# A change to a kernel

A Trainium2 kernel in raw Bass. Each change is traced through the code before it is run; then its result is given, and at the end why.

## The inputs

From the reference program:

~~~python
D_MODEL = 1024
BATCH = 1
SEQ = 256
DEPTH = 2
N_MEM = 256
D_MIX = D_MODEL
CONV_HEADS = 4
CONV_DIM = D_MIX // 4
CONV_WIDTH = 3
REC_HEADS = 4
REC_DIM = D_MIX // 2
REC_HEAD_DIM = REC_DIM // REC_HEADS
REC_EXPAND = 128
REC_FDIM = REC_HEADS * REC_EXPAND
CHUNK = 64
POOL_DIM = D_MIX - CONV_DIM - REC_DIM
POOL_WINDOWS = (2, 4, 8, 16)
POOL_GROUP = POOL_DIM // len(POOL_WINDOWS)
D_IN = 3 * CONV_DIM + 2 * REC_FDIM + 2 * REC_DIM + POOL_DIM
CA_HEADS = 4
CA_HEAD_DIM = D_MODEL // CA_HEADS
D_FF = 2816
ALPHA = (2.0 * DEPTH) ** 0.25
BETA = (8.0 * DEPTH) ** -0.25
LN_EPS = 1e-5
RMS_EPS = 1e-6
GRID_W = 64
CTX_LEN = 256
N_MIXERS = 2
N_HEADS = 8
N_KV_HEADS = 2
HEAD_DIM = D_MODEL // N_HEADS
KV_REP = N_HEADS // N_KV_HEADS
QKV_DIM = (N_HEADS + 2 * N_KV_HEADS) * HEAD_DIM
Q_BLOCK = 128
WINDOW = 128
ROPE_THETA = 10000.0
NEG_INF = -1e30
N_WINDOW_LAYERS = DEPTH // N_MIXERS
PEER_HEADS = 8
PEER_TOPK = 16
N_KEYS = 128
N_EXPERTS = N_KEYS * N_KEYS
PEER_QDIM = 256
def setup_inputs(seed=0):
    out = dict(first_inputs(seed))
    for name, value in second_inputs(seed + 1).items():
        if name != "x":
            out[name + "_2"] = value
    return out
def setup_inputs(seed=0):
    import zlib
    import numpy as np
    out = dict(_drawn_inputs(seed))
    spreads = {}
    factors = {'rec_norm_g': 8.0,
     'pool_scale': 7.025,
     'norm1_gain_2': 8.0,
     'norm2_gain_2': 4.326,
     'q_norm_gain_2': 8.0,
     'k_norm_gain_2': 8.0,
     'attn_sinks_2': 8.0}
    for name, (base, spread) in spreads.items():
        noise = np.random.default_rng([zlib.crc32(name.encode()), seed]).standard_normal(out[name].shape)
        drawn = base * np.exp(spread * noise) if base else spread * noise
        out[name] = __import__('jax').numpy.asarray(drawn.astype(out[name].dtype))
    for name, factor in factors.items():
        out[name] = (out[name] * factor).astype(out[name].dtype)
    return out
~~~

## The kernel

This version passes the check below. Parts that the changes do not touch are left out, as marked.

~~~python
from contextlib import ExitStack, contextmanager
import numpy as np
import concourse.bass as bass
from concourse import mybir
F32 = mybir.dt.float32
BF16 = mybir.dt.bfloat16
U32 = mybir.dt.uint32
U8 = mybir.dt.uint8
ALU = mybir.AluOpType
ACT = mybir.ActivationFunctionType
AX = mybir.AxisListType.X
P = 128
D = 1024
KT = D // P
T = 256
NB = T // P
# ... lines 17 to 29 left out
N_KEYS = 128
N_EXPERTS = N_KEYS * N_KEYS
PEER_H = 8
TOPK = 16
SLOTS = PEER_H * TOPK
LOWEST = -3.0e38
NEG = -1e30
WR = 4
# ... lines 38 to 43 stand in the diff
TURN_SLOTS = 2 * GR
FT_SLOTS = TURN_SLOTS // FT_STEP
HEAD_SLOTS = GR
# ... lines 47 to 49 left out
LATE_DOTS = SLOTS - FF_SLOTS - EARLY_DOTS - 8 * LEVEL_DOTS
MIX_SUMS = 8, 16, 16
assert sum(MIX_SUMS) + FF_SLOTS == SLOTS and LATE_DOTS % TURN_SLOTS == 0
CONSTS = dict(ident=128, mean_d=128, rot=128, cos=256, sin=256, rcount=512, restart=256,
              iota=16)
# ... lines 55 to 57 left out
    at, out = 0, {}
# ... lines 59 to 63 left out
class Lane:
    def __init__(self, eng, refills=()):
        self.eng, self.refills, self.loops, self.count = eng, refills, [], {}
    def begin(self, name):
        return 0 if name in self.refills else AHEAD.get(name, 0)
    def now(self, sem, back=0):
        v = self.count.setdefault(sem.name, self.begin(sem.name)) - back
        for reg, per in self.loops:
            if per.get(sem.name):
                v = reg * per[sem.name] + v
        return v
    def skip(self, sem, by):
        self.count[sem.name] = self.count.get(sem.name, self.begin(sem.name)) + by
    def next(self, sem, by=1):
        self.skip(sem, by)
        return self.now(sem)
    def adds(self, sem, by=1):
        self.skip(sem, by)
        return by
# ... lines 83 to 93 left out
def program(nc, a, out):
    with ExitStack() as ctx:
        def sems(names):
            return [ctx.enter_context(nc.semaphore(n)) for n in names.split()]
        (consts_in, window_in, vecs_in, masks_in, x_in, mem_in, ctx_in, subk_in) = sems(
            "consts_in window_in vecs_in masks_in x_in mem_in ctx_in subk_in")
        (chunk_done, gate_done, up_done, down_done) = sems(
            "chunk_done gate_done up_done down_done")
        (silu_done, hidden_done, resid_done, mean_done, centred_done, square_done, var_done, std_done,
         scaled_done, h_done) = sems(
            "silu_done hidden_done resid_done mean_done centred_done square_done var_done std_done "
            "scaled_done h_done")
        (layer_vecs, lb_max, lb_exp, eps_set, zeros_set) = sems(
            "layer_vecs lb_max lb_exp eps_set zeros_set")
        (z_done, f_done, log_done, decay_done, exp_done, qk_done, level_done, level_taken, o_done,
         o_square_done, o_ms_done, o_std_done) = sems(
            "z_done f_done log_done decay_done exp_done qk_done level_done level_taken o_done o_square_done "
            "o_ms_done o_std_done")
        (pooled_sums, pool_mm_done, pooled_done, conv_done, rec_done) = sems(
            "pooled_sums pool_mm_done pooled_done conv_done rec_done")
        (cs_done, cmax_done, cexp_done, cprob_done, cpt_done, cpt_taken, co_done, co_taken) = sems(
            "cs_done cmax_done cexp_done cprob_done cpt_done cpt_taken co_done co_taken")
        (c_silu, ada_taken, ada_done, mods_done, sq2_done, ms2_done, std2_done, norm2_done, mod2_done) = sems(
            "c_silu ada_taken ada_done mods_done sq2_done ms2_done std2_done norm2_done mod2_done")
        (qkv_taken, qk_sq_done, qk_ms_done, qk_std_done, rot_done, rot_taken, roped) = sems(
            "qkv_taken qk_sq_done qk_ms_done qk_std_done rot_done rot_taken roped")
        (s_done, s_max, sink_exp, s_exp, s_prob, pt_done, pt_taken, pv_done, pv_taken, x_added) = sems(
            "s_done s_max sink_exp s_exp s_prob pt_done pt_taken pv_done pv_taken x_added")
        (tm_done, tm_taken, pq_taken, sc_done, sc_taken, top_ready, top_exp, idx_done) = sems(
            "tm_done tm_taken pq_taken sc_done sc_taken top_ready top_exp idx_done")
        (idx_now_done, row_used, dots_done, gelu_done, pout_done, po_tm_done, x_final) = sems(
            "idx_now_done row_used dots_done gelu_done pout_done po_tm_done x_final")
        (pool_pause, dve_pause, dve_step, stored) = sems(
            "pool_pause dve_pause dve_step stored")
        weights_in = sems(" ".join(f"weights_{s}" for s in range(WR)))
        rows_in = sems(" ".join(f"rows_{s}" for s in range(GR)))
        ff_in = [sems(f"{part}_in_0 {part}_in_1") for part in ("gate", "up", "down")]
        ff_done = [gate_done, up_done, down_done]
        def sb(name, cols, dt=F32):
            return ctx.enter_context(nc.sbuf_tensor(name, [P, cols], dt))
        def view(tile, at, *dims):
            n = int(np.prod(dims))
            names = [f"d{i}" for i in range(len(dims))]
            if len(dims) == 1:
                return tile[:, at:at + n]
            return tile[:, at:at + n].rearrange(f"p ({' '.join(names)}) -> p {' '.join(names)}",
                                                **dict(zip(names[1:], dims[1:])))
# ... lines 141 to 145 left out
        h_tm = view(sb("h_tm", NB * D), 0, NB, D)
# ... lines 147 to 161 left out
        subk = view(sb("subk", L * 2 * N_KEYS), 0, L, 2, N_KEYS)
        mods = view(sb("mods", L * 48 * 2), 0, L, 48, 2)
        gains = view(sb("gains", L * 2 * 8 * 2), 0, L, 2, 8, 2)
        idx = view(sb("idx", NB * SLOTS, U32), 0, NB, SLOTS)
        idx_now = view(sb("idx_now", 2 * GR, U32), 0, 2, GR)
        gates = view(sb("gates", NB * SLOTS), 0, NB, SLOTS)
        dots = sb("dots", SLOTS)
        wts = sb("wts", SLOTS)
        stage = sb("stage", TURN_SLOTS)
        zeros = sb("zeros", 512, BF16)
        eps = sb("eps", 2)
        cond = sb("cond", 2 * KT)
        std = sb("std", T)
        stats = sb("stats", 64)
        lbs = sb("lbs", 32)
        arena = sb("arena", 19044)
# ... lines 178 to 180 left out
        ident, mean_d, rot = const("ident"), const("mean_d"), const("rot")
        cos, sin, restart, iota = const("cos"), const("sin"), const("restart"), const("iota")
# ... lines 183 to 207 left out
        silu = view(arena, 17444, 2, T)
        hidden = view(arena, 17956, 2, T)
        sq2 = view(arena, 0, KT, T)
        probs = [view(arena, at, REP, 2 * T) for at in (0, 13312)]
        over_sum = [view(arena, 15360 + 512 * i, REP, P) for i in range(2)]
        pscore = [view(arena, at, 2 * PEER_H, N_KEYS) for at in (0, 10240)]
        h2 = view(arena, 2048, KT, T)
        top_i = view(arena, 2048, 2 * PEER_H, TOPK)
        top_sc = [view(arena, 2304 + 128 * b, PEER_H, TOPK) for b in range(NB)]
        sel = [view(arena, 2560 + 128 * i, SLOTS) for i in range(6)]
        pos_u = arena[:, 3328:3712].bitcast(U32)
        qk_raw = view(arena, 4096, 10, T)
        qk_n = view(arena, 6656, 10, T)
        qk_r = view(arena, 9216, 10, T)
        pt = view(arena, 9216, 4, REP * P)
        o_t = view(arena, 11264, HEADS, T)
        pq_t = view(arena, 4096, 16, T)
        cand = view(arena, 8192, PEER_H, TOPK * TOPK)
        top_v = view(arena, 12288, 2 * PEER_H, TOPK)
        top_iu = arena[:, 12544:12800].bitcast(U32).rearrange("p (j k) -> p j k", k=TOPK)
        cand2 = view(arena, 12800, PEER_H, TOPK * TOPK)
        onehot = [view(arena, at, PEER_H, TOPK, TOPK) for at in (8192, 12800)]
        pscore2 = view(arena, 14848, 2 * PEER_H, N_KEYS)
        acc_second = [view(arena, 16896 + D * i, D) for i in range(2)]
        list_now = [arena[:, 14848:15360], arena[:, 15360:15872], arena[:, 15872:15936],
                    arena[:, 15936:16000].bitcast(U32)]
        ada_row = view(arena, 16896, 2, 512)
        ps_a = ctx.enter_context(nc.psum_tensor("ps_a", [P, 2048], F32))
        ps_b = ctx.enter_context(nc.psum_tensor("ps_b", [P, 1024], F32))
        ps_c = ctx.enter_context(nc.psum_tensor("ps_c", [P, 512], F32))
        ps_d = ctx.enter_context(nc.psum_tensor("ps_d", [P, 512], F32))
        acc_t = view(ps_a, 0, KT, T)
        block = ctx.enter_context(nc.Block())
        @block.sync
        def _(eng):
# ... lines 243 to 251 left out
            def chunk_loads(src, at, n):
                def load(s, row):
                    eng.wait_ge(chunk_done, sp.next(chunk_done))
                    eng.dma_start(wring[:, s, :], row).then_inc(weights_in[s], sp.adds(weights_in[s], 16))
                turns = n // WR
                per = {f"weights_{s}": 16 for s in range(WR)}
                if turns > 2:
                    with sp.loop(turns, chunk_done=WR, **per) as i:
                        for s in range(WR):
                            load(s, src[bass.ds(i * WR + (at + s), 1), :, :].rearrange("a p c -> (a p) c"))
                else:
                    for j in range(n):
                        load(j % WR, src[bass.ds(at + j, 1), :, :].rearrange("a p c -> (a p) c"))
            def ff_loads(tile, ft, part):
                eng.wait_ge(ff_done[part], sp.next(ff_done[part]))
# ... lines 267 to 272 stand in the diff
                                                                    down_done=FT_STEP)
            ff_layer = {k: 16 * FT for k in ff_per} | dict(gate_done=2 * FT, up_done=2 * FT, down_done=2 * FT)
            with sp.loop(L, chunk_done=MIX_CHUNKS, **{f"weights_{s}": 16 * MIX_CHUNKS // WR for s in range(WR)},
                         **ff_layer) as l:
                for w in range(2):
# ... lines 278 to 280 left out
                    if w == 0:
                        chunk_loads(a["mix_w"], l * MIX_CHUNKS, WR)
                    else:
                        chunk_loads(a["mix_w"], l * MIX_CHUNKS + (MIX_CHUNKS - WR), WR)
                    with sp.loop(FT_TURNS, **ff_turn) as i:
                        for ft in range(FT_STEP):
                            for part in range(3):
                                ff_loads(l * (2 * FT) + (w * FT + 2 + ft) + i * FT_STEP, ft, part)
# ... lines 289 to 298 stand in the diff
        @block.gpsimd
        def _(eng):
# ... lines 301 to 304 left out
            def gather(table, where):
                per = {f"rows_{s}": 32 for s in range(GR)}
                with po.loop(SLOTS // (2 * GR), row_used=2 * GR, idx_now_done=2, **per) as i:
                    for half in range(2):
                        eng.wait_ge(row_used, po.now(row_used, -1))
                        G.tensor_copy(
                            idx_now[:, half, :], where[:, bass.ds(i * (2 * GR) + half * GR, GR)]).then_inc(idx_now_done, po.adds(idx_now_done))
                        eng.wait_ge(idx_now_done, po.now(idx_now_done))
                        for s in range(GR):
                            eng.wait_ge(row_used, po.next(row_used))
                            pause()
                            G.indirect_dma_start(
                                rows[:, s, :], None, table,
                                bass.IndirectOffsetOnAxis(ap=idx_now[:, half, s:s + 1], axis=0)).then_inc(rows_in[s], po.adds(rows_in[s], 16))
            slots = dict(row_used=2 * SLOTS, idx_now_done=4 * SLOTS // (2 * GR),
                         **{f"rows_{s}": 64 * SLOTS // (2 * GR) for s in range(GR)})
            with po.loop(L, idx_done=1, **slots) as l:
                eng.wait_ge(idx_done, po.next(idx_done))
# ... lines 323 to 326 left out
            with po.loop(L, idx_done=NB, **{k: 2 * v for k, v in slots.items()}):
                for b in range(NB):
                    eng.wait_ge(idx_done, po.next(idx_done))
# ... lines 330 to 333 left out
        def _(eng):
            pe = Lane(eng)
            mm = nc.tensor.matmul
            def chunk(s):
                eng.wait_ge(weights_in[s], pe.next(weights_in[s], 16))
                return wring[:, s, :]
            def acc_groups(src, act_ready=None):
                for j in range(KT):
# ... lines 342 to 346 left out
                    ins.then_inc(chunk_done, pe.adds(chunk_done))
            def fm_group(c, bank, src, act_ready=None):
                for t in range(2):
                    w = chunk((c + t) % WR)
                    for k in range(KT):
                        if t == 0 and act_ready:
                            act_ready(k)
                        ins = mm(bank[:, t * T:(t + 1) * T], w[:, k * P:(k + 1) * P], src[:, k, :],
                                 start=k == 0, stop=k == KT - 1)
                    ins.then_inc(chunk_done, pe.adds(chunk_done))
# ... lines 357 to 412 left out
            def attention(blocks, windowed):
# ... lines 414 to 448 left out
                pe.skip(pt_taken, 2)
# ... lines 450 to 453 left out
            def peer_scores(l):
                rms()
# ... lines 456 to 474 stand in the diff
                    ins.then_inc(sc_done, pe.adds(sc_done))
                eng.wait_ge(sc_taken, pe.next(sc_taken))
            def finish():
                eng.wait_ge(pout_done, pe.next(pout_done, NB))
                for k in range(KT):
                    for b in range(NB):
                        ins = nc.tensor.transpose(acc_t[:, k, b * P:(b + 1) * P], h_tm[:, b, k * P:(k + 1) * P], ident)
                ins.then_inc(po_tm_done, pe.adds(po_tm_done))
            eng.sem_inc(chunk_done, AHEAD["chunk_done"])
# ... lines 484 to 654 left out
        def _(eng):
            ac = Lane(eng)
            def act(out, in_, func, **k):
                return nc.scalar.activation(out, in_, func, **k)
# ... lines 659 to 671 left out
            def qkv(l, groups, first_block):
                def deviation(g):
                    eng.wait_ge(qk_ms_done, ac.next(qk_ms_done))
                    act(view(arena, 9216 + 512 * g, 512), ps_a[:, (g % 2) * 512:(g % 2 + 1) * 512], ACT.Sqrt,
                        scale=D / P, bias=eps[:, 1:2]).then_inc(qk_std_done, ac.adds(qk_std_done))
                for n, g in enumerate(groups):
                    bank = ps_b[:, (g % 2) * 512:(g % 2 + 1) * 512]
                    gain = second[:, sc_["q_gain" if g < 4 else "k_gain"][0] + l:][:, 0:1]
                    eng.wait_ge(chunk_done, ac.next(chunk_done, 2))
                    act(view(arena, 9216 + 512 * g, 512), bank, ACT.Square).then_inc(qk_sq_done, ac.adds(qk_sq_done))
                    act(view(arena, 4096 + 512 * g, 512), bank, ACT.Copy, scale=gain).then_inc(
# ... lines 683 to 685 left out
                eng.wait_ge(chunk_done, ac.next(chunk_done, 2))
                act(view(vals_tile, first_block * T, 512), ps_b[:, 512:1024], ACT.Copy).then_inc(
                    qkv_taken, ac.adds(qkv_taken))
                deviation(groups[-1])
            def attention(blocks, sink):
# ... lines 691 to 700 left out
                for u in range(units):
# ... lines 702 to 704 left out
                    for j in blocks:
                        eng.wait_ge(pt_done, ac.next(pt_done))
                        act(pt[:, j, :], (ps_c, ps_d)[j % 2][:, :], ACT.Copy).then_inc(pt_taken, ac.adds(pt_taken))
# ... lines 708 to 710 left out
                    act(o_t[:, REP * g:REP * (g + 1), b * P:(b + 1) * P],
                        ps_b[:, (u % 2) * 512:(u % 2 + 1) * 512].rearrange("p (r t) -> p r t", t=P),
                        ACT.Copy).then_inc(pv_taken, ac.adds(pv_taken))
# ... lines 714 to 728 stand in the diff
                    ins.then_inc(sc_taken, ac.adds(sc_taken))
            def top_exps(b):
                eng.wait_ge(top_ready, ac.next(top_ready))
                act(top_sc[b], top_sc[b], ACT.Exp).then_inc(top_exp, ac.adds(top_exp))
            def ada():
                with ac.loop(ADA_CHUNKS // (2 * WR), chunk_done=2 * WR, ada_taken=2):
                    for half in range(2):
                        eng.wait_ge(chunk_done, ac.next(chunk_done, WR))
                        act(ada_row[0:2, half, :], ps_b[0:2, half * 512:(half + 1) * 512], ACT.Copy).then_inc(
# ... lines 738 to 758 left out
            def feed_forward():
                def tile(ft):
                    eng.wait_ge(up_done, ac.next(up_done))
                    act(
                        silu[:, ft % 2, :], ps_b[:, (ft % 2) * 512:(ft % 2) * 512 + T], ACT.Silu).then_inc(silu_done, ac.adds(silu_done))
# ... lines 764 to 877 left out
        def _(eng):
# ... lines 879 to 881 left out
            def bcast(ap, *shape):
                return ap.to_broadcast([P, *shape])
# ... lines 884 to 928 left out
            def attention(blocks, windowed):
                n = len(blocks) * P
                for u in range(NB * GROUPS):
# ... lines 932 to 944 left out
                    V.tensor_scalar(stats[:, 4:8], stats[:, 0:4], -1.0 if windowed else -SCALE, None,
                                    ALU.mult).then_inc(s_max, ve.adds(s_max))
# ... lines 947 to 949 left out
                    if windowed:
                        V.tensor_tensor(stats[:, 8:12], stats[:, 8:12], stats[:, 16:20], ALU.add).then_inc(
# ... lines 952 to 957 left out
                    V.tensor_tensor(over_sum[u % 2], bcast(ident.unsqueeze(1), REP, P),
                                    bcast(stats[:, 20:24].unsqueeze(2), REP, P), ALU.mult).then_inc(
                        s_prob, ve.adds(s_prob))
                ve.skip(pt_done, 2 * len(blocks))
            def gated_add(x, ps, l, part, who, added, ready=None):
                for k in range(KT):
                    if ready is not None and k % 2 == 0:
                        eng.wait_ge(ready, ve.next(ready, 2))
                    V.scalar_tensor_tensor(x[:, k, :], ps[:, k, :], mods[:, l, 24 * part + 16 + k, who:who + 1],
                                           x[:, k, :], ALU.mult, ALU.add).then_inc(added, ve.adds(added))
            def best_step(step, values, left, top, at):
                if step == 2:
                    return V.match_replace(left, top[:, 0:8], values, LOWEST)
                src, best = (values, slice(0, 8)) if step < 2 else (left, slice(8, 16))
                if step in (0, 3):
                    return V.max(top[:, best], src)
                return V.max_index(at[:, best], top[:, best], src)
            places = pos_u[:, 0:SLOTS].rearrange("p (h k) -> p h k", k=TOPK)
            key_lists = [(pscore[b], pscore2, top_v, top_iu) for b in range(NB)]
            sum_lists = [(cand, cand2, top_sc[b], places) for b in range(NB)]
            def sums_of_best():
                eng.wait_ge(dve_step, ve.now(dve_step))
                V.tensor_copy(top_i, top_iu).then_inc(dve_step, ve.adds(dve_step))
                halves = top_v.rearrange("p (h c) a -> p h c a", c=2)
                V.tensor_tensor(cand.rearrange("p h (a b) -> p h a b", b=TOPK),
                                bcast(halves[:, :, 0, :].unsqueeze(3), PEER_H, TOPK, TOPK),
                                bcast(halves[:, :, 1, :].unsqueeze(2), PEER_H, TOPK, TOPK),
                                ALU.add).then_inc(dve_step, ve.adds(dve_step))
                eng.wait_ge(dve_step, ve.now(dve_step))
            ID_PARTS = 5
            def expert_ids(l, b, part):
                ids = top_i.rearrange("p (h c) a -> p h c a", c=2)
                flat = [o.rearrange("p h k a -> p (h k) a") for o in onehot]
                eng.wait_ge(dve_step, ve.now(dve_step))
                if part == 0:
                    V.tensor_copy(stats[:, 0:8], top_sc[b][:, :, 0]).then_inc(dve_step, ve.adds(dve_step))
                    V.tensor_scalar(pos_u[:, SLOTS:2 * SLOTS], pos_u[:, 0:SLOTS], 4, None,
                                    ALU.logical_shift_right).then_inc(dve_step, ve.adds(dve_step))
                    V.tensor_scalar(pos_u[:, 2 * SLOTS:], pos_u[:, 0:SLOTS], 15, None,
                                    ALU.bitwise_and).then_inc(dve_step, ve.adds(dve_step))
                    eng.wait_ge(dve_step, ve.now(dve_step))
                    V.tensor_tensor(top_sc[b], top_sc[b], bcast(stats[:, 0:8].unsqueeze(2), PEER_H, TOPK),
                                    ALU.subtract).then_inc(top_ready, ve.adds(top_ready))
                    for c in range(2):
                        V.tensor_copy(sel[c], pos_u[:, (1 + c) * SLOTS:(2 + c) * SLOTS]).then_inc(
                            dve_step, ve.adds(dve_step))
                elif part == 1:
                    for c in range(2):
                        V.tensor_tensor(flat[c], bcast(sel[c].unsqueeze(2), SLOTS, TOPK),
                                        bcast(iota.unsqueeze(1), SLOTS, TOPK),
                                        ALU.is_equal).then_inc(dve_step, ve.adds(dve_step))
                elif part == 2:
                    for c in range(2):
                        V.tensor_tensor(onehot[c], onehot[c], bcast(ids[:, :, c, :].unsqueeze(2), PEER_H, TOPK, TOPK),
                                        ALU.mult).then_inc(dve_step, ve.adds(dve_step))
                elif part == 3:
                    for c in range(2):
                        V.tensor_reduce(sel[2 + c], flat[c], AX, ALU.add).then_inc(dve_step, ve.adds(dve_step))
                else:
                    V.tensor_scalar(sel[4], sel[2], float(N_KEYS), float(l * N_EXPERTS), ALU.mult,
                                    ALU.add).then_inc(dve_step, ve.adds(dve_step))
                    eng.wait_ge(dve_step, ve.now(dve_step))
                    V.tensor_tensor(sel[5], sel[4], sel[3], ALU.add).then_inc(dve_step, ve.adds(dve_step))
                    eng.wait_ge(dve_step, ve.now(dve_step))
                    V.tensor_copy(idx[:, b, :], sel[5]).then_inc(idx_done, ve.adds(idx_done))
            def top_experts(l, b):
                eng.wait_ge(sc_taken, ve.next(sc_taken))
                for step in range(5):
                    for j in range(2 * PEER_H):
                        best_step(step, *(v[:, j, :] for v in key_lists[b])).then_inc(dve_step, ve.adds(dve_step))
                    eng.wait_ge(dve_step, ve.now(dve_step))
                sums_of_best()
                for step in range(5):
                    for h in range(PEER_H):
                        best_step(step, *(v[:, h, :] for v in sum_lists[b])).then_inc(dve_step, ve.adds(dve_step))
                    eng.wait_ge(dve_step, ve.now(dve_step))
                for part in range(ID_PARTS):
                    expert_ids(l, b, part)
            def gate_experts(b):
                gate = gates[:, b, :].rearrange("p (h k) -> p h k", k=TOPK)
                eng.wait_ge(top_exp, ve.next(top_exp))
                V.tensor_reduce(stats[:, 8:16], top_sc[b], AX, ALU.add).then_inc(dve_step, ve.adds(dve_step))
# ... lines 1040 to 1042 left out
                V.tensor_tensor(gate, top_sc[b], bcast(stats[:, 16:24].unsqueeze(2), PEER_H, TOPK),
                                ALU.mult).then_inc(dve_step, ve.adds(dve_step))
# ... lines 1045 to 1081 left out
            def phase_end(summing, out, acc):
                eng.wait_ge(row_used, ve.now(row_used))
                if summing:
                    V.tensor_tensor(out, acc[0], acc[1], ALU.add).then_inc(pout_done, ve.adds(pout_done))
# ... lines 1086 to 1089 left out
            def weigh(gate):
                eng.wait_ge(gelu_done, ve.next(gelu_done))
                V.tensor_tensor(wts[:, :], wts[:, :], gate, ALU.mult).then_inc(dve_step, ve.adds(dve_step))
                eng.wait_ge(dve_step, ve.now(dve_step))
            per_turn = dict(row_used=TURN_SLOTS, dve_step=1, **{f"rows_{s}": 16 * TURN_SLOTS // GR for s in range(GR)})
            def plain_turns(summing, b, at):
                with ve.loop((SLOTS - at) // TURN_SLOTS, **per_turn) as i:
                    turn_begin(summing, i, at)
                    turn_slots(summing, h_tm[:, b, :], 0, TURN_SLOTS, acc_second)
                    turn_end(summing, i, at)
            def first_block_peer(l):
                h, half = h_tm[:, 0, :], SLOTS // 2
                turns = half // TURN_SLOTS
                eng.wait_ge(sc_taken, ve.next(sc_taken))
                for at, n, lists in ((0, 2 * PEER_H // turns, key_lists[1]), (half, PEER_H // turns, sum_lists[1])):
                    with ve.loop(turns, **per_turn | dict(dve_step=4 + 5 * n)) as i:
                        turn_begin(False, i, at)
                        now = [t[:, 0:n * c].rearrange("p (j k) -> p j k", j=n)
                               for t, c in zip(list_now, (512 // n, 512 // n, TOPK, TOPK))]
                        V.tensor_copy(now[0], lists[0][:, bass.ds(i * n, n), :]).then_inc(dve_step, ve.adds(dve_step))
                        for step in range(5):
                            eng.wait_ge(dve_step, ve.now(dve_step))
                            eng.sem_inc(dve_pause, 1)
                            for q in range(n):
                                best_step(step, *(t[:, q, :] for t in now)).then_inc(dve_step, ve.adds(dve_step))
# ... lines 1115 to 1146 left out
            eng.wait_ge(dve_step, ve.now(dve_step))
            V.memset(eps[:, 1:2], RMS_EPS).then_inc(eps_set, ve.adds(eps_set))
            eng.sem_inc(row_used, AHEAD["row_used"])
            eng.sem_inc(hidden_done, AHEAD["hidden_done"])
            eng.wait_ge(vecs_in, 32)
            eng.wait_ge(consts_in, 16)
            raw = [vec(first, fc, "lb", l * n_first, 4) for l in range(L)]
            V.tensor_tensor(lbs[:, 24:28], raw[0], raw[1], ALU.max).then_inc(dve_step, ve.adds(dve_step))
            eng.wait_ge(dve_step, ve.now(dve_step))
            V.tensor_tensor(lbs[:, 0:4], raw[0], lbs[:, 24:28], ALU.subtract).then_inc(dve_step, ve.adds(dve_step))
            eng.wait_ge(dve_step, ve.now(dve_step))
            V.tensor_tensor(lbs[:, 4:8], raw[1], lbs[:, 24:28], ALU.subtract).then_inc(lb_max, ve.adds(lb_max))
            eng.wait_ge(lb_exp, ve.next(lb_exp))
            V.tensor_tensor(lbs[:, 16:20], lbs[:, 8:12], lbs[:, 12:16], ALU.add).then_inc(dve_step, ve.adds(dve_step))
# ... lines 1161 to 1163 left out
            for l in range(L):
                V.tensor_tensor(
                    lbs[:, 4 * l:4 * l + 4], lbs[:, 8 + 4 * l:12 + 4 * l], lbs[:, 20:24], ALU.mult).then_inc(dve_step, ve.adds(dve_step))
            eng.wait_ge(dve_step, ve.now(dve_step))
            V.tensor_tensor(lbs[:, 8:12], lbs[:, 0:4], lbs[:, 4:8], ALU.add).then_inc(dve_step, ve.adds(dve_step))
# ... lines 1169 to 1172 left out
            for l in range(L):
                V.tensor_scalar(
                    vec(first, fc, "omlb", l * n_first, 4), raw[l], -1.0, 1.0, ALU.mult, ALU.add).then_inc(dve_step, ve.adds(dve_step))
# ... lines 1176 to 1178 left out
            ve.skip(chunk_done, QKV_CHUNKS)
            qk_norm(range(5), False, 0)
            attention([0, 1], False)
            def project_out(x, l, who):
                gated_add(x, acc_t, l, 0, who, x_added, chunk_done)
# ... lines 1184 to 1190 stand in the diff
                gate_experts(b)
            modulation(1)
            eng.wait_ge(dve_step, ve.now(dve_step))
            eng.wait_ge(idx_done, ve.now(idx_done))
# ... lines 1195 to 1202 left out
            def feed_forward(h, summing):
                at = SLOTS - FF_SLOTS if summing else 0
                def tile(ft):
# ... lines 1206 to 1208 left out
                    V.scalar_tensor_tensor(
                        hidden[:, ft % 2, :], ps_b[:, (ft % 2) * 512 + T:(ft % 2 + 1) * 512], 0.5, silu[:, ft % 2, :],
                        ALU.mult, ALU.mult).then_inc(hidden_done, ve.adds(hidden_done))
# ... lines 1212 to 1224 left out
            def layer_norm(wait=0):
                for j in range(4):
                    if wait == 2 or (wait and j == 0):
                        eng.wait_ge(chunk_done, ve.next(chunk_done, wait))
                    V.scalar_tensor_tensor(
                        resid[:, 2 * j:2 * j + 2, :], x_t[:, 2 * j:2 * j + 2, :], ALPHA, acc_t[:, 2 * j:2 * j + 2, :],
                        ALU.mult, ALU.add).then_inc(resid_done, ve.adds(resid_done))
                eng.wait_ge(mean_done, ve.next(mean_done))
                eng.wait_ge(resid_done, ve.now(resid_done))
                for j in range(4):
                    V.tensor_tensor(
                        resid[:, 2 * j:2 * j + 2, :], resid[:, 2 * j:2 * j + 2, :],
                        bcast(ps_c[:, 0:T].unsqueeze(1), 2, T), ALU.subtract).then_inc(centred_done, ve.adds(centred_done))
# ... lines 1238 to 1246 left out
            with ve.loop(L, chunk_done=MIX_CHUNKS, up_done=2 * FT, silu_done=2 * FT, down_done=2 * FT, hidden_done=2 * FT,
# ... lines 1248 to 1352 left out
                for g, dst in enumerate((pool_s[0], pool_s[1], pool_s[0], pool_s[1])):
                    t, half = g // 2, slice(64 * (g % 2), 64 * (g % 2) + 64)
# ... lines 1355 to 1367 left out
                V.tensor_tensor(dec[0], view(ps_a, 1024, REC_H, T), r, ALU.mult).then_inc(dve_step, ve.adds(dve_step))
# ... lines 1369 to 1386 left out
                for b in range(NB):
                    eng.wait_ge(cs_done, ve.next(cs_done))
                    mx, neg = stats[:, 48 + 4 * b:52 + 4 * b], stats[:, 24 + 4 * b:28 + 4 * b]
                    V.tensor_reduce(
                        mx, view(ps_a, b * 1024, CA_H, T), AX, ALU.max).then_inc(dve_step, ve.adds(dve_step))
                    eng.wait_ge(dve_step, ve.now(dve_step))
                    V.tensor_scalar(neg, mx, -CA_SCALE, None, ALU.mult).then_inc(cmax_done, ve.adds(cmax_done))
                for b in range(NB):
# ... lines 1395 to 1398 left out
                    V.tensor_tensor(
                        ca_e[b], ca_e[b], bcast(stats[:, 48 + 4 * b:52 + 4 * b].unsqueeze(2), CA_H, T), ALU.mult).then_inc(cprob_done, ve.adds(cprob_done))
# ... lines 1401 to 1406 left out
            for l in range(L):
# ... lines 1408 to 1411 left out
                ve.skip(chunk_done, QKV_CHUNKS)
                qk_norm(range(5), True, T)
                attention([0, 1, 2, 3], l == 1)
# ... lines 1415 to 1421 stand in the diff
                eng.wait_ge(po_tm_done, ve.next(po_tm_done))
                gated_add(x_t, acc_t, l, 1, 0, x_final)
                eng.wait_ge(x_final, ve.now(x_final))
DVE_STEPS = 74
def shape_constants():
# ... lines 1427 to 1435 left out
    half = P // 2
    inv = np.float32(10000.0) ** (-np.arange(0, half, 2, dtype=np.float32) / np.float32(half))
    place = np.stack([t // 64, t % 64]).astype(np.float32)
# ... lines 1439 to 1462 left out
    def act(v):
        return v.T.reshape(KT, P, T).transpose(1, 0, 2)
# ... lines 1465 to 1510 left out
~~~

## The check

Each version is built for the chip and then run in the instruction-level simulator with its race detector on. The run must end, and the outputs must be finite and agree with the reference within bounds. A version can fail by a data race, a semaphore race, a deadlock, NaN or inf, wrong values, a read of memory that it has not written, or a refusal by the build. The simulator fills memory that was never written with NaN and refuses most reads of bytes that still belong to an earlier tile.

## Change 1, to the kernel above

~~~diff
--- before.py
+++ after.py
@@ -38,6 +38,7 @@
 MIX_CHUNKS = 64
 ADA_CHUNKS, QKV_CHUNKS, WO_CHUNKS, PQ_CHUNKS = 48, 12, 8, 16
 SECOND_CHUNKS = ADA_CHUNKS + QKV_CHUNKS + WO_CHUNKS + PQ_CHUNKS
+PQ_AT = SECOND_CHUNKS - PQ_CHUNKS
 GR = 8
 FT_STEP = 4
 FT_TURNS = (FT - 2) // FT_STEP
@@ -267,6 +268,7 @@
                 eng.dma_start(
                     fw[:, ft % 2, part, :], a["ffn"][bass.ds(tile, 1), part, :, :].rearrange("a p c -> (a p) c")).then_inc(ff_in[part][ft % 2], sp.adds(ff_in[part][ft % 2], 16))
             chunk_loads(a["second_w"], 0, SECOND_CHUNKS)
+            chunk_loads(a["second_w"], PQ_AT, PQ_CHUNKS)
             chunk_loads(a["second_w"], SECOND_CHUNKS, ADA_CHUNKS)
             ff_per = {f"{n}_in_{s}": 16 for n in ("gate", "up", "down") for s in range(2)}
             ff_turn = {k: 16 * FT_STEP // 2 for k in ff_per} | dict(gate_done=FT_STEP, up_done=FT_STEP,
@@ -289,10 +291,12 @@
                     if w == 0:
                         chunk_loads(a["mix_w"], l * MIX_CHUNKS + WR, MIX_CHUNKS - 2 * WR)
             chunk_loads(a["second_w"], ADA_CHUNKS, SECOND_CHUNKS - ADA_CHUNKS)
+            chunk_loads(a["second_w"], PQ_AT, PQ_CHUNKS)
             chunk_loads(a["second_w"], SECOND_CHUNKS + ADA_CHUNKS + 8, 4)
             eng.wait_ge(chunk_done, sp.now(chunk_done))
             eng.dma_start(window, a["window"]).then_inc(window_in, 16)
             chunk_loads(a["second_w"], SECOND_CHUNKS + ADA_CHUNKS, SECOND_CHUNKS - ADA_CHUNKS)
+            chunk_loads(a["second_w"], SECOND_CHUNKS + PQ_AT, PQ_CHUNKS)
             eng.wait_ge(x_final, sp.next(x_final, 3 * KT))
             eng.dma_start(out, x_t).then_inc(stored, 16)
             eng.wait_ge(stored, 16)
@@ -456,19 +460,25 @@
                 for k in range(KT):
                     eng.wait_ge(mod2_done, pe.next(mod2_done))
                 for b in range(NB):
-                    for k in range(KT):
-                        ins = nc.tensor.transpose(ps_a[:, b * D + k * P:b * D + (k + 1) * P],
-                                                  h2[:, k, b * P:(b + 1) * P], ident)
-                ins.then_inc(tm_done, pe.adds(tm_done))
-                for g in range(8):
-                    if g >= 2:
-                        eng.wait_ge(pq_taken, pe.next(pq_taken))
-                    fm_group(2 * g, ps_b[:, (g % 2) * 512:(g % 2 + 1) * 512], h2)
-                eng.wait_ge(pq_taken, pe.next(pq_taken, 2))
-                eng.wait_ge(tm_taken, pe.next(tm_taken))
-                for b in range(NB):
+                    for g in range(PQ_CHUNKS // WR):
+                        if g >= 2:
+                            eng.wait_ge(pq_taken, pe.next(pq_taken))
+                        for t in range(WR):
+                            w = chunk(t)
+                            for k in range(KT):
+                                ins = mm(ps_b[:, (g % 2) * 512 + t * P:(g % 2) * 512 + (t + 1) * P],
+                                         w[:, k * P:(k + 1) * P], h2[:, k, b * P:(b + 1) * P],
+                                         start=k == 0, stop=k == KT - 1)
+                            ins.then_inc(chunk_done, pe.adds(chunk_done))
+                    eng.wait_ge(pq_taken, pe.next(pq_taken, 2))
                     if b:
                         eng.wait_ge(sc_taken, pe.next(sc_taken))
+                        for c in range(NB):
+                            for k in range(KT):
+                                ins = nc.tensor.transpose(ps_a[:, c * D + k * P:c * D + (k + 1) * P],
+                                                          h2[:, k, c * P:(c + 1) * P], ident)
+                        ins.then_inc(tm_done, pe.adds(tm_done))
+                        eng.wait_ge(tm_taken, pe.next(tm_taken))
                     for j in range(2 * PEER_H):
                         ins = mm(ps_a[:, j * N_KEYS:(j + 1) * N_KEYS], pq_t[:, j, b * P:(b + 1) * P],
                                  subk[:, l, j % 2, :], start=True, stop=True)
@@ -714,15 +724,18 @@
             def peer_scores(src, l, who):
                 ac.skip(chunk_done, WO_CHUNKS)
                 rms(src, l, 1, who, x_added)
-                eng.wait_ge(tm_done, ac.next(tm_done))
-                for j in range(4):
-                    ins = act(h_tm[:, j // 2, (j % 2) * 512:(j % 2 + 1) * 512], ps_a[:, j * 512:(j + 1) * 512], ACT.Copy)
-                ins.then_inc(tm_taken, ac.adds(tm_taken))
-                for g in range(8):
-                    eng.wait_ge(chunk_done, ac.next(chunk_done, 2))
-                    act(pq_t[:, 2 * g:2 * g + 2, :],
-                                           ps_b[:, (g % 2) * 512:(g % 2 + 1) * 512], ACT.Copy).then_inc(pq_taken, ac.adds(pq_taken))
                 for b in range(NB):
+                    for g in range(PQ_CHUNKS // WR):
+                        eng.wait_ge(chunk_done, ac.next(chunk_done, WR))
+                        act(pq_t[:, WR * g:WR * (g + 1), b * P:(b + 1) * P],
+                            ps_b[:, (g % 2) * 512:(g % 2 + 1) * 512].rearrange("p (j t) -> p j t", t=P),
+                            ACT.Copy).then_inc(pq_taken, ac.adds(pq_taken))
+                    if b:
+                        eng.wait_ge(tm_done, ac.next(tm_done))
+                        for j in range(4):
+                            ins = act(h_tm[:, j // 2, (j % 2) * 512:(j % 2 + 1) * 512],
+                                      ps_a[:, j * 512:(j + 1) * 512], ACT.Copy)
+                        ins.then_inc(tm_taken, ac.adds(tm_taken))
                     eng.wait_ge(sc_done, ac.next(sc_done))
                     for j in range(4):
                         ins = act(pscore[b][:, 4 * j:4 * j + 4, :], ps_a[:, j * 512:(j + 1) * 512], ACT.Copy)
@@ -1184,7 +1197,7 @@
             project_out(ctx_t, 0, 1)
             eng.wait_ge(x_added, ve.now(x_added))
             rms(ctx_t)
-            ve.skip(chunk_done, PQ_CHUNKS)
+            ve.skip(chunk_done, NB * PQ_CHUNKS)
             for b in range(NB):
                 top_experts(0, b)
             for b in range(NB):
@@ -1415,7 +1428,7 @@
                 project_out(x_t, l, 0)
                 eng.wait_ge(x_added, ve.now(x_added))
                 rms(x_t)
-                ve.skip(chunk_done, PQ_CHUNKS)
+                ve.skip(chunk_done, NB * PQ_CHUNKS)
                 top_experts(l, 0)
                 first_block_peer(l)
                 second_block_peer(l)
~~~

### Trace

1. The diff, hunk by hunk:
 - Constants: `PQ_AT = SECOND_CHUNKS - PQ_CHUNKS` = 84 - 16 = 68.
 - Sync, context pass: 16 more chunks, from 68, after the first 84; ring `wring`, semaphores `weights_s`, `chunk_done`.
 - Sync, two x passes: 16 more chunks from 68, and from 84 + 68 = 152.
 - PE `peer_scores`: the projection is done once per block b, N = 128 into `ps_b`; the transposes of `h2` into `ps_a` move inside b = 1; touches `pq_taken`, `sc_taken`, `tm_done`, `tm_taken`.
 - ACT `peer_scores`: `pq_t` copied by block, four heads at a time; the `h_tm` copy moves to b = 1.
 - DVE, two places: `ve.skip(chunk_done, ...)` goes from 16 to 32.

2. Ring loads. The context pass loads 84 chunks, 21 turns of `WR` = 4, then 4 more turns. Slot s always gets chunks congruent to s, so the following ADA load starts at slot 0. Each x pass loads 36 = 9 turns, then 4. PE takes `chunk(t)` for t = 0..3 in each g: slots 0, 1, 2, 3, four times per block, 8 takes per slot per pass. SP gives 4 per slot from the old load and 4 from the new, each worth 16. For b = 0 the chunks are 68..83, for b = 1 again 68..83; heads j = 4g + t match. The counts agree.

3. `chunk_done`. PE increments once per chunk: 16 per block, 32 per pass. ACT takes `ac.next(chunk_done, WR)` 4 times per block, also 32. DVE skips `NB * PQ_CHUNKS` = 32. SP takes one per load. These totals agree. SP's wait before the window load uses its own running `sp.now(chunk_done)`, which moves with the added loads.

4. `pq_taken`. PE per block: g = 0 and 1 take none, g = 2 and 3 take one each, then 2: four. ACT increments four per block. Trip g = 2 overwrites `ps_b` columns 0..511 after the first ACT copy; g = 3 overwrites 512..1023 after the second. At b = 1, g = 0 follows the four-copy wait. Each t fills `(g % 2) * 512 + t * 128`; the last ends at 1024. One group of 512 fp32 fills one bank, and the four accumulation groups follow one another and are not interleaved, so a later `first_mm` only clears bits of groups already finished. That is the zero-region rule of the Trainium skill's PSUM page, and it does no harm here.

5. Can the engines block each other? PE b = 0: project, take pq, scores, `sc_done`. ACT b = 0: four copies, then waits `sc_done`, copies `pscore[0]`, `sc_taken` = 1. PE b = 1: projects (ACT copies), takes `sc_taken` 1, transposes, `tm_done`; ACT waits `tm_done`, copies `h_tm`, `tm_taken`; PE takes it, scores, `sc_done` 2; ACT copies, `sc_taken` 2; PE takes it after the loop. No cycle appears.

6. `ps_a`. Scores b = 0 now come without transposes before them. `acc_t`, the earlier user, is read by `gated_add`, whose `x_added` is what `rms(src, l, 1, who, x_added)` is handed on ACT, and PE waits for `mod2_done` after that chain. The inner lines of `rms` are left out, but the previous version wrote `ps_a` at the same point with its transposes. At b = 1 the transposes wait on `sc_taken`, after ACT read the b = 0 scores; the second scores wait on `tm_taken`. ACT copies finish in the FIFO, and the increment is on the last copy. This bank use closes.

7. New operands. ACT output `pq_t[:, 4g:4g+4, b*128:...]` is [P, 4, 128] with a step of 256, and its source is [P, 4, 128] of `ps_b`: equal shapes, both fp32, legal for ACT. For g = 3 the heads are 12..15. Scores of b = 0 read only columns 0..127 of `pq_t`, all written by then; b = 1 reads 128..255.

8. Arena lifetimes. The b = 1 projection now reads `h2` after block 0's scores are out. `h2 = view(arena, 2048, KT, T)` covers 2048 + 8 * 256 = 2048..4095. Over the same bytes lie `top_i` (2048..2303), `top_sc[0]` (2304..2431), `top_sc[1]` (2432..2559), `sel` (2560..3327) and `pos_u` (3328..3711). `pscore[0]` is 0..2047, so it is clear of `h2`; `pscore[1]` 10240..12287 and `pq_t` 4096..8191 are also clear.

9. Can DVE write those while PE still reads `h2`? `top_experts(l, 0)` begins with `eng.wait_ge(sc_taken, ve.next(sc_taken))`, met by the first increment, which ACT gives after the b = 0 score copies. It then runs five steps over 16 lists, touching `pscore[0]`, `pscore2`, `top_v` and `top_iu` (14848.., 12288.., 12544..), all outside `h2`. Then `sums_of_best` waits only on `dve_step`, DVE's own semaphore, and executes `V.tensor_copy(top_i, top_iu)`. That writes 2048..2303, which is `h2[:, 0, :]` for both blocks.

10. What does PE read meanwhile? After its b = 0 score matmuls PE goes straight to b = 1: g = 0..3, each of 16 chunks reading `h2[:, k, 128:256]` for k = 0..7, hence `h2[:, 0, 128:256]` = 2176..2303 sixteen times. Later it transposes `h2[:, k, c*P:(c+1)*P]` for both c, which reads 2048..4095. Nothing PE signals from these reads (`chunk_done`, `tm_done`) is waited on by DVE between the first `sc_taken` and `top_i`: the `chunk_done` count is only skipped. Does another wait order them indirectly? The second `sc_taken` would, but DVE takes it in `first_block_peer`, or at the second `top_experts`, after all of block 0's search.

11. Further writes by block 0: `best_step` with `sum_lists[0]` writes `top_sc[0]` and `places`; `expert_ids` writes `pos_u` and `sel`. They cover 2304..3711, that is `h2` for k = 1..6. So the overlap reaches well beyond one tile. In the old order all reads of `h2` came before the b = 0 scores, so `sc_done` and then `sc_taken` covered them. The new order takes that cover away. The 80 DVE instructions before `top_i` give delay, but no order. The b = 1 projection also needs 16 newly loaded chunks, so it is not instantaneous.

12. Other buffers of block 0's search against b = 1 work: `cand` 8192..10239 and `cand2` 12800..14847 miss `pq_t` and `pscore[1]`. `h_tm` is written before the second `sc_taken`, and its peer reader waits for that. These close.

13. Weighing: counts, ring slots, PSUM and shapes close. The unordered pair is PE reading `h2` for b = 1 against DVE writing `top_i`, `top_sc[0]`, `pos_u` and `sel`, present on every schedule and first met in the context pass. If the write lands early, values would also go wrong, but the race should be reported first. The forecast is a data race in SBUF.

Verdict before the run: it fails with a data race (chance of passing: 4 in 100).

### Result

The version failed with a data race.

~~~text
RaceCondition: Single-core race (core 0)
WRITE(arena) without proper synchronization with prior op READ(arena) which is PE instruction #614, but this WRITE is only synchronized with PE instructions through #525.
Prior Instruction I-2689 :  PE Matmult wait:S[weights_3]>=384 out=[dt.float32@ps_b_set+384:[[1024, 128], [1, 128]]] in=[dt.float32@arena_set+2176:[[19044, 128], [1, 128]], dt.float32@wring_set+3072:[[4096, 128], [1, 128]]] start_tensor_calc=True stop_tensor_calc=False tile_size=(128, 128) tile_position=(0, 0) 
Current Instruction I-7221 : DVE TensorCopy wait:S[dve_step]>=113 out=[dt.float32@arena_set+2048:[[19044, 128], [1, 256]]] in=[dt.uint32@arena_set+12544:[[19044, 128], [1, 256]]]  update:S[dve_step]++1
~~~

## Trying a fix

Steps 9 and 10 found this: DVE's I-7221 writes `top_i` at arena 2048..2303, unordered with PE's I-2689 reading `h2` from 2176. DVE needs PE's later reads finished; `tm_done`, on the last transpose, follows them all and also covers step 11's writes.

~~~diff
--- before.py
+++ after.py
@@ -1040,4 +1040,6 @@
                         best_step(step, *(v[:, j, :] for v in key_lists[b])).then_inc(dve_step, ve.adds(dve_step))
                     eng.wait_ge(dve_step, ve.now(dve_step))
+                if b == 0:
+                    eng.wait_ge(tm_done, ve.next(tm_done))
                 sums_of_best()
                 for step in range(5):
~~~

The wait orders block 0's writes of `top_i`, `top_sc`, `pos_u` and `sel` after both projections and all transposes. `tm_done` rises once per pass, and `top_experts` with b = 0 runs once per pass, so counts match. PE reaches the transposes using only ACT and the loads, so no cycle appears. The key search still overlaps block 1's projection. The remaining risk is a fault hidden in later passes or left-out lines. Chance of passing: 88 in 100.

The patched version passed the check.

The pass confirms that ordering by `tm_done` closes this race and that no further fault fails the check; the patched version was not run on a chip. The patch cures the fault with one wait that follows every read of `h2`; it is slightly wider than the bytes need, since block 0's search overwrites nothing of k = 7 and the write of `cand` is held too. It gives up one overlap: from `sums_of_best` on, block 0's search no longer runs beside block 1's projection and transposes. Block 1's searches already wait for the second `sc_taken`.

## Why change 1 failed

A write must be ordered after an earlier read of the same bytes by another engine; the Trainium skill's architecture overview calls unsynchronised access to one memory a real hazard. Before the change, all reads of `h2` preceded the first block's score matmuls, so `sc_done` and the first `sc_taken` covered them. A chip could compute wrong queries; the failing version was not run on one.

The trace in hindsight. The forecast was right. Steps 9 and 10 decided it: the one `sc_taken` that DVE takes before the write covers none of the `h2` reads that PE makes for block 1.

Step 11 is false in one place: "They cover 2304..3711". Block 0 writes `top_sc[0]` at 2304 to 2431, then `sel` and `pos_u` at 2560 to 3711. Columns 2432 to 2559 are `top_sc[1]`, untouched by that search. Parts of k = 1 to 6 are still hit.

Steps 1, 2 and 7 call the index j of `pq_t` a head. `PEER_H` is 8, so there are no heads 12 to 15: j counts 16 query parts, two for each head, as `subk[:, l, j % 2, :]` and the `(h c)` split with c = 2 show. The index ranges and shapes in those steps hold.

Step 6 rests on left-out lines of `rms` and on what the earlier version did. The failing run alone did not settle that step or the closures in later code; the pass of the patched version shows no fault there in the simulator.

To carry over. When part of an engine's work moves behind an increment that releases another engine, list every read and write that the increment no longer follows. In SBUF, compare its byte range with all aliased views that the released engine touches, with a write on at least one side, before a wait that does follow that access.
